# A change to a kernel

A Trainium2 kernel in Tile for eight cores. Each change is traced through the code before it is run; then its result is given, and at the end why.

## The inputs

From the reference program:

~~~python
D_MODEL = 2048
BATCH = 1
SEQ = 256
DEPTH = 1
D_MIX = D_MODEL
DA_WIDTH = D_MIX // 2
DA_HEADS = 8
DA_V_DIM = DA_WIDTH // DA_HEADS
DA_HEAD_DIM = DA_V_DIM // 2
HG_WIDTH = D_MIX - DA_WIDTH
HG_HEADS = 8
HG_V_DIM = HG_WIDTH // HG_HEADS
HG_K_DIM = 128
HG_KEY_WIDTH = HG_HEADS * HG_K_DIM
HG_CHUNK = 64
SPLIT_SIZES = (DA_WIDTH, DA_WIDTH, DA_WIDTH, HG_KEY_WIDTH, HG_KEY_WIDTH, HG_WIDTH, HG_WIDTH)
D_IN = sum(SPLIT_SIZES)
Q_BLOCK = 128
NUM_BUCKETS = 32
MAX_DISTANCE = 128
N_MEM = 256
MEM_HEADS = 4
MEM_HEAD_DIM = D_MODEL // MEM_HEADS
D_FF = 5632
CONV_WIDTH = 3
EPS = 1e-6
kernel_name = "hymba_diffattn_hgrn2_convffn_block"
_drawn_inputs = setup_float32
def setup_float32(seed: int = 0) -> dict:
    key = jax.random.key(0)
    ks = jax.random.split(key, 24)
    f32 = jnp.float32
    def nrm(k, shape, scale):
        return jax.random.normal(k, shape, f32) * scale
    def gain(k, shape):
        return 1.0 + 0.1 * jax.random.normal(k, shape, f32)
    L = DEPTH
    return {
        "x": nrm(ks[0], (BATCH, SEQ, D_MODEL), 1.0),
        "mem": nrm(ks[1], (BATCH, N_MEM, D_MODEL), 1.0),
        "w_in": nrm(ks[2], (L, D_MODEL, D_IN), D_MODEL ** -0.5),
        "w_out": nrm(ks[3], (L, D_MIX, D_MODEL), D_MIX ** -0.5),
        "norm_mix_w": gain(ks[4], (L, D_MODEL)),
        "lam_q1": nrm(ks[5], (L, DA_HEAD_DIM), 0.1),
        "lam_k1": nrm(ks[6], (L, DA_HEAD_DIM), 0.1),
        "lam_q2": nrm(ks[7], (L, DA_HEAD_DIM), 0.1),
        "lam_k2": nrm(ks[8], (L, DA_HEAD_DIM), 0.1),
        "da_subln_w": gain(ks[9], (L, DA_V_DIM)),
        "hg_lb_raw": nrm(ks[10], (L + 1, HG_KEY_WIDTH), 0.5),
        "hg_norm_w": gain(ks[11], (L, HG_V_DIM)),
        "rel_bias": nrm(ks[12], (NUM_BUCKETS, DA_HEADS), 0.5),
        "norm_mem_w": gain(ks[13], (L, D_MODEL)),
        "mem_kv_norm_w": gain(ks[14], (L, D_MODEL)),
        "w_mq": nrm(ks[15], (L, D_MODEL, D_MODEL), D_MODEL ** -0.5),
        "w_mkv": nrm(ks[16], (L, D_MODEL, 2 * D_MODEL), D_MODEL ** -0.5),
        "w_mo": nrm(ks[17], (L, D_MODEL, D_MODEL), D_MODEL ** -0.5),
        "norm_ffn_w": gain(ks[18], (L, D_MODEL)),
        "w_up": nrm(ks[19], (L, D_MODEL, 2 * D_FF), D_MODEL ** -0.5),
        "conv_w": nrm(ks[20], (L, CONV_WIDTH, 2 * D_FF), CONV_WIDTH ** -0.5),
        "conv_b": nrm(ks[21], (L, 2 * D_FF), 0.02),
        "w_down": nrm(ks[22], (L, D_FF, D_MODEL), D_FF ** -0.5),
        "final_norm_w": gain(ks[23], (D_MODEL,)),
    }
def setup_float32(seed=0):
    import zlib
    import numpy as np
    out = dict(_drawn_inputs(seed))
    spreads = {}
    factors = {'lam_q1': 33.6,
     'lam_k2': 2.791,
     'norm_mem_w': 5.917,
     'mem_kv_norm_w': 4.142,
     'conv_b': 13.361}
    for name, (base, spread) in spreads.items():
        noise = np.random.default_rng([zlib.crc32(name.encode()), seed]).standard_normal(out[name].shape)
        drawn = base * np.exp(spread * noise) if base else spread * noise
        out[name] = __import__('jax').numpy.asarray(drawn.astype(out[name].dtype))
    for name, factor in factors.items():
        out[name] = (out[name] * factor).astype(out[name].dtype)
    return out
def setup_inputs():
    return {k: jnp.asarray(v).astype(jnp.bfloat16) for k, v in setup_float32(0).items()}
~~~

## The kernel

This version passes the check below. Parts that the changes do not touch are left out, as marked.

~~~python
import math
import numpy as np
import concourse.bass as bass
from concourse import mybir
BF = mybir.dt.bfloat16
FH = mybir.dt.float16
F32 = mybir.dt.float32
I16 = mybir.dt.int8
ALU = mybir.AluOpType
ACTF = mybir.ActivationFunctionType
AX = mybir.AxisListType
GROUPS = [list(range(8))]
ALL8 = ("core_a", "core_b", "hbm")
D = 2048
EPS = 1e-6
NEG = -1e30
def input_shard_spec():
    return {
        "x": (None, None, ALL8),
        "w_in": (None, None, ALL8),
        "w_out": (None, None, ALL8),
        "w_mo": (None, None, ALL8),
        "w_down": (None, None, ALL8),
        "w_mq": (None, ALL8, None),
        "mem": (None, ALL8, None),
        "rel_bias": (None, ALL8),
        "hg_lb_raw": (None, ALL8),
    }
def t5_bucket_ranges():
    n = np.arange(0, 256)
    nf = np.maximum(n, 1).astype(np.float32)
    large = 16 + (np.log(nf / np.float32(16)) / np.float32(math.log(128 / 16)) * np.float32(16)).astype(np.int32)
    large = np.minimum(large, 31)
    b = np.where(n < 16, n, large)
    out = []
    for k in range(32):
        idx = np.nonzero(b == k)[0]
        if len(idx):
            out.append((k, int(idx[0]), int(idx[-1])))
    return out
def kernel(tc, ins, outs):
    nc = tc.nc
    V, S, P, T, SY = nc.vector, nc.scalar, nc.gpsimd, nc.tensor, nc.sync
    pid = SY.partition_id()
    pidT, pidV, pidS = T.partition_id(), V.partition_id(), S.partition_id()
    baseV = V.compute_val((8 - pidV) * 256)
    offV = [V.compute_val((baseV + i * 256) & 1792) for i in range(8)]
    offT = [T.compute_val((i + (pidT + (i + 1)) // 8) * 256) for i in range(7)]
    sb = tc.alloc_tile_pool(name="sb", bufs=1)
    wk = tc.alloc_tile_pool(name="wk", bufs=2)
    pp = tc.alloc_tile_pool(name="pp", bufs=6, space=bass.MemoryType.PSUM)
    pm = tc.alloc_tile_pool(name="pm", bufs=2, space=bass.MemoryType.PSUM)
    dr = tc.alloc_tile_pool(name="dr", bufs=1, space=bass.MemoryType.DRAM)
    def bank(name, dt=F32):
        return pp.tile([128, 512 if dt == F32 else 1024], dt, name=name, tag="b")
    def mbank(name, dt=F32):
        return pm.tile([128, 512 if dt == F32 else 1024], dt, name=name, tag="m")
    SYNC = mybir.DependencyInfo(mybir.DependencyClass.Sync, mybir.DependencyReason.DATA)
    class Ordered:
        def __enter__(self):
            self.g = tc.manual_schedule(engines={mybir.EngineType.DVE, mybir.EngineType.Activation})
            self.g.__enter__()
        def __exit__(self, *a):
            self.g.__exit__(*a)
    order_pe = tc.manual_schedule(engines={mybir.EngineType.PE, mybir.EngineType.SP})
    order_pe.__enter__()
    def ag(dst, src, stream, pat="R p f -> S p R f", rearrange=False):
        with tc.collective(replica_groups=GROUPS, shared_outs=[dst], sems=1, stream=stream) as cc:
            (recv,) = cc.sems
            kw = {"rearrange": pat} if rearrange else {"repeat": pat}
            inc = cc.remote_dma_broadcast_einops(dst, src, remote_sem=recv, **kw)
            cc.wait_inc(recv, inc, acquire=[dst])
    start = Ordered()
    start.__enter__()
    prA = sb.tile([16, 128], BF, name="prA")
    S.dma_start(out=prA[:], in_=ins["norm_mix_w"][0].rearrange("(k p) -> k p", p=128))
    S.preload_act_table_set("natural_log_exp_and_others")
    chain = []
    gates = {}
    def bulk(out, in_, lag=3, gate=None):
        d = SY.dma_start(out=out, in_=in_)
        if gate is not None:
            gates.setdefault(gate, []).append(d)
        if len(chain) >= lag:
            tc.add_manual_dep(d.ins, chain[-lag].ins.name, SYNC, reason="bounded number of bulk loads in flight")
        chain.append(d)
        return d
    ones_b = sb.tile([128, 128], BF, name="ones_b")
    V.memset(ones_b[:], 1.0)
    pw0 = bank("pw0")
    def raise_clock(*ns):
        for n in ns:
            T.matmul(
                pw0[:, 0 : n * 128].rearrange("p (a b) -> p a b", a=n),
                ones_b[:],
                ones_b[:].unsqueeze(1).broadcast_to([128, n, 128]),
                start=True,
                stop=True,
            )
    raise_clock(4, 4)
    T.matmul(pw0[:, 0:64], ones_b[:], ones_b[:, bass.ds(pidT * 8, 64)], start=True, stop=True)
    raise_clock(2)
    tabr = sb.tile([1, 32], BF, name="tabr")
    S.dma_start(out=tabr[:], in_=ins["rel_bias"].rearrange("b o -> o b"))
    prB = sb.tile([64, 128], BF, name="prB")
    V.memset(prB[:], 0.0)
    prC = sb.tile([32, 128], BF, name="prC")
    V.memset(prC[:], 0.0)
    lam_in = sb.tile([128, 4, 64], BF, name="lam_in")
    xr = sb.tile([128, 2, 256], BF, name="xr")
    fnw = sb.tile([128, 256], BF, name="fnw")
    toep = sb.tile([128, 256], BF, name="toep")
    vecd = dr.tile([1, 384], BF, name="vecd")
    rowB, cwr = {}, {}
    vec = sb.tile([1, 384], BF, name="vec", tag="Rv")
    V.memset(vec[:], NEG)
    V.memset(vec[0:1, bass.ds(pidV * 8, 8)], NEG)
    x_v = ins["x"][0].rearrange("(t p) n -> p t n", p=128)
    ks = [2 * r + kk for kk in range(2) for r in range(8)]
    w_in = sb.tile([128, 16, 896], BF, name="w_in", tag="R28")
    wi_v = ins["w_in"][0].rearrange("(k p) n -> p k n", p=128)
    jm = sb.tile([128, 2 * D], BF, name="jm", tag="R8d")
    mjk, min_ = jm[0:32, 0:D], jm[0:32, D : 2 * D]
    wkvq = sb.tile([128, 12288], BF, name="wkvq", tag="R24")
# ... lines 125 to 128 left out
    w_out = sb.tile([128, 16, 256], BF, name="w_out", tag="R8o")
    wo_v = ins["w_out"][0].rearrange("(k p) n -> p k n", p=128)
    w_mo = sb.tile([128, 16, 256], BF, name="w_mo", tag="R8m")
    wmo_v = ins["w_mo"][0].rearrange("(k p) n -> p k n", p=128)
    w_up = sb.tile([128, 16, 2, 704], BF, name="w_up")
    wu_v = ins["w_up"][0].rearrange("(k p) (s n) -> p k s n", p=128, s=2)
    SY.dma_start(out=xr[:], in_=x_v)
    small = [(prC[0:16], ins["mem_kv_norm_w"][0].rearrange("(k p) -> k p", p=128))]
    small.append((prC[16:17, :], ins["da_subln_w"][0:1]))
    small.append((prC[17:18, :], ins["hg_norm_w"][0:1]))
    small.append((prC[18:20, :], ins["hg_lb_raw"][0:2]))
    for i, nm in enumerate(("norm_mem_w", "norm_ffn_w")):
        small.append(
            (prC[20 + 2 * i : 22 + 2 * i, :], ins[nm][0:1, bass.ds(pid * 256, 256)].rearrange("o (t p) -> (o t) p", p=128))
        )
    for i, nm in enumerate(("lam_q1", "lam_q2", "lam_k1", "lam_k2")):
        small.append((lam_in[:, i, :], ins[nm][0:1].broadcast_to([128, 64])))
    cw_v = ins["conv_w"][0].rearrange("j (s n) -> j s n", s=2)
    cb_v = ins["conv_b"].rearrange("o (s n) -> o s n", s=2)
    for j in range(4):
        src = cw_v[j] if j < 3 else cb_v[0]
        rr = j * 10
        small.append(
            (
                prB[rr : rr + 10, :],
                src[:, bass.ds(pid * 704 + 64, 640)].rearrange("s (t p) -> s t p", p=128),
            )
        )
        for s in range(2):
            cwr[(j, s)] = 128 + rr + s * 5
        rr = 40 + j
        small.append((prB[rr : rr + 1, :].rearrange("o (s n) -> o s n", s=2), src[:, bass.ds(pid * 704, 64)].unsqueeze(0)))
        cwr[(j, "m")] = 128 + rr
    for k in range(16):
        d = SY.dma_start(out=w_in[:, k], in_=wi_v[:, ks[k]])
        if k == 2:
            gates["x"] = [d]
        if k == 3:
            SY.dma_start(out=min_, in_=ins["mem"][0])
        for o_, i_ in small[k : k + 1] if k < 10 else ():
            SY.dma_start(out=o_, in_=i_)
    idb = sb.tile([128, 128], BF, name="idb")
    V.memset(idb[:], 0.0)
    P.affine_select(
        out=idb[:], in_=idb[:], pattern=[[-1, 128]], compare_op=ALU.not_equal, fill=1.0, base=0, channel_multiplier=1
    )
    xT = sb.tile([128, 16, 256], BF, name="xT", tag="R8c")
    xTs = sb.tile([128, 2, 256], BF, name="xTs", tag="R8b")
    xsp = sb.tile([128, 2], F32, name="xsp")
    xsr = sb.tile([128, 8, 2], F32, name="xsr")
    xpt = [mbank("xpt", BF), mbank("xpt", BF)]
    for kk in range(2):
        for t in range(2):
            T.transpose(xpt[kk][:, t * 128 : t * 128 + 128], xr[:, t, kk * 128 : kk * 128 + 128], idb[:])
    pvpA = bank("pvpA", BF)
    T.transpose(pvpA[:, 0:16], prA[:], idb[0:16, 0:16])
    raise_clock(4, 4, 4, 4, 4)
    pvA = sb.tile([128, 16], F32, name="pvA")
    w_inh = w_in[:].bitcast(FH)
    def w_scale(k):
        V.tensor_scalar_mul(w_inh[:, k], w_in[:, k], pvA[:, ks[k] : ks[k] + 1])
    x_done = V.tensor_copy(xTs[:, 0], xpt[0][:, 0:256])
    ag(xT[:, 0:8], xTs[:, 0], "x0")
    for d in gates["x"]:
        tc.add_manual_dep(d.ins, x_done.ins.name, SYNC, reason="after the exchange of x")
    V.tensor_copy(pvA[:], pvpA[:, 0:16])
    w_scale(0)
    x_done = V.tensor_copy(xTs[:, 1], xpt[1][:, 0:256])
    ag(xT[:, 8:16], xTs[:, 1], "x1")
    for t in range(2):
        S.activation(jm[:, 0:256], xr[:, t], ACTF.Square, accum_out=xsp[:, t : t + 1])
    ag(xsr[:], xsp[:], "xs")
    for b, lo, hi in t5_bucket_ranges():
        n = hi - lo + 1
        d = P.tensor_copy(vec[0:1, 255 - hi : 255 - lo + 1], tabr[0:1, b : b + 1].broadcast_to([1, n]))
        tc.add_manual_dep(d.ins, x_done.ins.name, SYNC, reason="after the exchange of x")
    P.dma_start(out=vecd[:], in_=vec[:])
    exb = sb.tile([128, 128], BF, name="exb")
    d = P.memset(exb[:], 0.0)
    tc.add_manual_dep(d.ins, x_done.ins.name, SYNC, reason="after the exchange of x")
    P.affine_select(
        out=exb[:], in_=exb[:], pattern=[[1, 128]], compare_op=ALU.not_equal, fill=1.0, base=-127, channel_multiplier=1
    )
    for h in range(2):
        for t in range(2):
            bulk(wq[:, t, h * 1024 : h * 1024 + 1024], wq_v[:, t, h * 1024 : h * 1024 + 1024])
    for kq in range(4):
        bulk(
            wkv[:, 0, kq * 4 : kq * 4 + 4],
            wkv_v[:, 0, kq * 4 : kq * 4 + 4, bass.ds(pid * 256, 256)],
            gate="proj" if kq > 1 else None,
        )
    bulk(toep[:], bass.AP(vecd.tensor, vecd.offset, [[1, 128], [1, 256]]))
    for kq in range(4):
        bulk(wkv[:, 1, kq * 4 : kq * 4 + 4], wkv_v[:, 1, kq * 4 : kq * 4 + 4, bass.ds(pid * 256, 256)])
    late = small[10:]
    for kq in range(4):
        bulk(w_out[:, kq * 4 : kq * 4 + 4], wo_v[:, kq * 4 : kq * 4 + 4])
        SY.dma_start(out=late[kq][0], in_=late[kq][1])
    up_loads = [(448, 704, s, k0, 4) for s in range(2) for k0 in range(0, 16, 4)]
    up_loads += [(0, 448, s, k0, 2) for s in range(2) for k0 in range(0, 16, 2)]
    def load_up():
        up_gates = {1: "lg0", 3: "lg", 6: "p0", 8: "x2s", 10: "x2"}
        for i, (lo, hi, s, k0, nk_) in enumerate(up_loads):
            bulk(
                w_up[:, k0 : k0 + nk_, s, lo:hi],
                wu_v[:, k0 : k0 + nk_, s, bass.ds(pid * 704 + lo, hi - lo)],
                lag=3 if i < 8 else 6,
                gate=up_gates.get(i),
            )
    for kq in range(4):
        bulk(w_mo[:, kq * 4 : kq * 4 + 4], wmo_v[:, kq * 4 : kq * 4 + 4], gate={2: "mix0", 3: "mix"}.get(kq))
        SY.dma_start(out=late[4 + kq][0], in_=late[4 + kq][1])
    load_up()
    SY.dma_start(
        out=fnw[:],
        in_=ins["final_norm_w"].rearrange("(o n) -> o n", o=1)[:, bass.ds(pid * 256, 256)].broadcast_to([128, 256]),
    )
    idh = sb.tile([128, 128], FH, name="idh")
    V.tensor_copy(idh[:], idb[:])
    epsc = sb.tile([128, 1], F32, name="epsc")
    V.memset(epsc[:], EPS)
    mhalf = sb.tile([128, 1], F32, name="mhalf")
    V.memset(mhalf[:], -0.5)
    levels = [64, 32, 16, 8, 4, 2, 1]
    mats = sb.tile([128, 9, 128], BF, name="mats")
    d = S.copy(mats[:], ones_b[:].unsqueeze(1).broadcast_to([128, 9, 128]))
    tc.add_manual_dep(d.ins, x_done.ins.name, SYNC, reason="after the exchange of x")
    masks = {}
    for b in levels[3:]:
        masks[b] = sb.tile([128, 128], I16, name=f"mask{b}")
    def aff(ap, pattern, op, base, cm):
        P.affine_select(out=ap, in_=ap, pattern=pattern, compare_op=op, fill=0.0, base=base, channel_multiplier=cm)
    aff(mats[:, 0], [[-1, 128]], ALU.is_gt, 0, 1)
    aff(mats[:, 8], [[1, 128]], ALU.is_ge, 0, -1)
    for li, b in enumerate(levels):
        n = 64 // b
        mv = mats[:, li + 1].rearrange("p (n t b) -> p n t b", t=2, b=b)
        lo, hi = mv[:, :, 0], mv[:, :, 1]
        aff(lo, [[-2 * b, n], [-1, b]], ALU.is_gt, 0, 1)
# ... lines 269 to 271 left out
    mdiag = sb.tile([128, 128], I16, name="mdiag")
    V.tensor_copy(mdiag[:], idh[:])
    pvB = sb.tile([128, 64], F32, name="pvB")
    pvC = sb.tile([128, 32], F32, name="pvC")
    def load_pvB():
        pvpB = mbank("pvpB", BF)
        T.transpose(pvpB[:, 0:64], prB[:], idb[0:64, 0:64])
        V.tensor_copy(pvB[:], pvpB[:, 0:64])
    def load_pvC():
        pvpC = mbank("pvpC", BF)
        T.transpose(pvpC[:, 0:32], prC[:], idb[0:32, 0:32])
        V.tensor_copy(pvC[:], pvpC[:, 0:32])
    def col(i):
        return pvC[:, i : i + 1] if i < 128 else pvB[:, i - 128 : i - 127]
    def rstd_from(ss, n, name, act=False):
        r = wk.tile(list(ss.shape), F32, name=name, tag=name)
        V.tensor_scalar(r[:], ss, 1.0 / n, EPS, op0=ALU.mult, op1=ALU.add)
        if act:
            S.activation(r[:], r[:], ACTF.Ln)
            S.activation(r[:], r[:], ACTF.Exp, scale=-0.5)
        else:
            P.tensor_tensor(r[:], r[:], mhalf[:, 0:1].broadcast_to(list(ss.shape)), op=ALU.pow)
        return r
    def warm(n):
        pw = mbank("pw")
        for _ in range(n):
            T.matmul(pw[:], idb[:], mats[:, 0:4].rearrange("p a b -> p (a b)"), start=True, stop=True)
    snd = sb.tile([128, 2048], FH, name="snd", tag="R8a")
    pj = [bank(f"pj{i}") for i in range(4)]
    def proj(k):
        for i in range(7):
            T.matmul(
                pj[i // 2][:, (i % 2) * 256 : (i % 2) * 256 + 256],
                w_inh[:, k, i * 128 : i * 128 + 128],
                xT[:, k],
                start=(k == 0 and i % 2 == 0),
                stop=(k == 15),
                skip_group_check=True,
            )
    for k in range(3):
        if k:
            w_scale(k)
        proj(k)
    w_scale(3)
    for k in range(4, 10):
        w_scale(k)
    for k in range(3, 6):
        proj(k)
    load_pvC()
    nmr = sb.tile([128, 2], F32, name="nmr")
    V.tensor_scalar_mul(nmr[:], pvC[:, 20:22], 512.0**-0.5)
    mr = sb.tile([32, 1], F32, name="mr")
    S.activation(mjk, min_, ACTF.Square, accum_out=mr[:])
    S.activation(mr[:], mr[:], ACTF.Ln, scale=1.0 / D, bias=epsc[0:32])
    S.activation(mr[:], mr[:], ACTF.Exp, scale=-0.5)
    xss = sb.tile([128, 2], F32, name="xss")
    V.tensor_reduce(xss[:], xsr[:].rearrange("p r t -> p t r"), AX.X, ALU.add)
    S.activation(xss[:], xss[:], ACTF.Ln, scale=1.0 / D, bias=epsc[:])
    S.activation(xss[:], xss[:], ACTF.Exp, scale=-0.5)
    lb = sb.tile([128, 4], F32, name="lb")
    V.tensor_sub(lb[:, 0:1], col(19), col(18))
    S.activation(lb[:, 1:2], lb[:, 0:1], ACTF.Exp)
    w_scale(10)
    m16 = min_.bitcast(FH)
    V.tensor_scalar_mul(m16, min_, mr[:])
    lamt = sb.tile([128, 2, 64], F32, name="lamt")
    V.tensor_mul(lamt[:], lam_in[:, 0:2], lam_in[:, 2:4])
    lams = sb.tile([128, 4], F32, name="lams")
    V.tensor_reduce(lams[:, 0:2], lamt[:], AX.X, ALU.add)
    S.activation(lams[:, 0:2], lams[:, 0:2], ACTF.Exp)
    w_scale(11)
    for k in range(6, 10):
        proj(k)
# ... lines 345 to 347 left out
    mS = sb.tile([128, 16, 32], FH, name="mS", tag="Rv")
# ... lines 349 to 353 left out
    mT = sb.tile([128, 8, 16, 32], FH, name="mT", tag="R8b")
    ag(mT[:].rearrange("p r k n -> p r (k n)"), mS[:].rearrange("p k n -> p (k n)"), "mem")
    for b in levels[3:]:
        d = P.memset(masks[b][:], 0)
        tc.add_manual_dep(d.ins, mem_done.ins.name, SYNC, reason="after the exchange of the memory")
# ... lines 359 to 364 left out
    for k in range(12, 16):
        w_scale(k)
    def diag(r, name):
        dg = sb.tile([128, 2, 256], BF, name=name, tag="R1a")
        rh = sb.tile([128, 2], BF, name=name + "h")
        V.tensor_copy(rh[:], r[:])
        rl = sb.tile([128, 2], F32, name=name + "l")
        V.tensor_sub(rl[:], r[:], rh[:])
        for t in range(2):
            o = t * 128
            V.tensor_scalar_mul(dg[:, 0, o : o + 128], idh[:], r[:, t : t + 1])
            S.mul(dg[:, 1, o : o + 128], idh[:], rl[:, t : t + 1])
        return dg
    def rows(dst, dg):
        for i in range(2):
            T.matmul(dst, ones_b[:], dg[:, i], start=(i == 0), stop=(i == 1))
    xdg = diag(xss, "xdg")
    R1 = sb.tile([128, 256], F32, name="R1", tag="R1b")
    KO = 12
    for k in range(10, KO):
        proj(k)
    for ii in ((0, 1), (2, 3), (4, 5), (6,)):
        for i in ii:
            for k in range(KO, 16):
                T.matmul(
                    pj[i // 2][:, (i % 2) * 256 : (i % 2) * 256 + 256],
                    w_inh[:, k, i * 128 : i * 128 + 128],
                    xT[:, k],
                    start=False,
                    stop=(k == 15),
                    skip_group_check=True,
                )
            if i == 1:
                pR1 = mbank("pR1")
                rows(pR1[:, 0:256], xdg)
                V.tensor_copy(R1[:], pR1[:, 0:256])
                V.memset(snd[:, bass.ds(offV[7], 256)], 0.0)
        for i in ii:
            snd_done = V.tensor_mul(
                snd[:, bass.ds(offV[i], 256)], pj[i // 2][:, (i % 2) * 256 : (i % 2) * 256 + 256], R1[:]
            )
    wqT = sb.tile([128, 16, 256], BF, name="wqT", tag="R8c")
    for g in range(4):
        pt = (bank if g > 1 else mbank)("wqp", BF)
        for k in range(4):
            for t in range(2):
# ... lines 411 to 414 left out
                )
        (V.tensor_copy if g > 1 else S.copy)(wqT[:, g * 4 : g * 4 + 4].rearrange("p a b -> p (a b)"), pt[:])
    V.tensor_scalar_add(lb[:, 1:2], lb[:, 1:2], 1.0)
    V.reciprocal(lb[:, 2:3], lb[:, 1:2])
    V.tensor_scalar(lb[:, 3:4], lb[:, 2:3], -1.0, 1.0, op0=ALU.mult, op1=ALU.add)
    V.tensor_scalar_mul(lb[:, 0:1], lb[:, 3:4], -1.0)
    lbv, oml, noml = lb[:, 2:3], lb[:, 3:4], lb[:, 0:1]
    sub8 = sb.tile([128, 1], F32, name="sub8")
# ... lines 423 to 425 left out
    nlam = lams[:, 3:4]
    start.__exit__(None, None, None)
    rc = sb.tile([128, 2048], FH, name="rc", tag="R4")
    ag(
        rc[:].rearrange("p (r f) -> p r f", r=8),
        snd[:].rearrange("p (r f) -> p r f", r=8),
# ... lines 432 to 435 left out
    for d in gates["proj"]:
        tc.add_manual_dep(d.ins, snd_done.ins.name, SYNC, reason="after the exchange of the projection")
    heads = Ordered()
    heads.__enter__()
    kvs = sb.tile([128, 4, 256], FH, name="kvs", tag="R2")
    kvx = sb.tile([128, 5, 2048], FH, name="kvx", tag="R28")
# ... lines 442 to 444 left out
    Asb = sb.tile([128, 2, 1024], FH, name="Asb")
    def kv_send(s):
        ag(kva[:, s], kvs[:, 2 * s : 2 * s + 2].rearrange("p a b -> p (a b)"), f"kv{s}")
    def kv_proj(s):
        pk = mbank("pk")
        for k in range(16):
            for ct in range(2):
# ... lines 452 to 459 left out
                if ct == 1 and k == 15:
                    def out():
                        if s == 0:
                            S.copy(kvs[:, 0:2].rearrange("p a b -> p (a b)"), pk[:])
                            kv_send(0)
                        else:
                            held["v"] = vt = sb.tile([128, 512], FH, name="vt", tag="R1a")
                            V.tensor_copy(vt[:], pk[:])
                    pend.append(out)
                yield 1
    def mem_work():
        yield from kv_proj(0)
        yield from kv_proj(1)
        for dt in range(2):
            for hp in range(2):
                pa = (bank if dt else mbank)("pa")
                for hh in range(2):
                    h = hp * 2 + hh
                    for i in range(4):
# ... lines 479 to 486 left out
                        if hh == 1 and i == 3:
                            if hp:
                                pend.append(
                                    lambda dt=dt, pa=pa: S.mul(Asb[:, dt, 512:1024], pa[:], nmr[:, dt : dt + 1])
                                )
                            else:
                                pend.append(
                                    lambda dt=dt, pa=pa: V.tensor_scalar_mul(Asb[:, dt, 0:512], pa[:], nmr[:, dt : dt + 1])
# ... lines 495 to 497 left out
    def flush():
        while pend:
            pend.pop(0)()
    def fill(n):
        flush()
        for _ in range(n):
            if len(pend) > 1 or next(mw, 0) == 0:
                return
    pq, ph, pvi, pg = bank("pq"), bank("ph"), bank("pvi"), bank("pg")
    fill(12)
# ... lines 508 to 514 left out
    qz = sb.tile([128, 2, 256], FH, name="qz")
    d = P.memset(qz[:], 0.0)
    tc.add_manual_dep(d.ins, mem_done.ins.name, SYNC, reason="after the exchange of the memory")
    kT = sb.tile([128, 256], FH, name="kT")
    q16 = sb.tile([128, 256], FH, name="q16")
    vi = sb.tile([128, 2, 2, 128], FH, name="vi")
    def inv1pexp_a(src, name):
        e = wk.tile([128, 256], F32, name=name + "e", tag="f1k", bufs=5)
        S.activation(e[:], src, ACTF.Exp, scale=-1.0)
        return e
    def inv1pexp_b(e):
        V.tensor_scalar(e[:], e[:], 1.0, 1e18, op0=ALU.add, op1=ALU.min)
        S.activation(e[:], e[:], ACTF.Ln)
        S.activation(e[:], e[:], ACTF.Exp, scale=-1.0)
    fr = inv1pexp_a(ph[:, 256:512], "f")
    S.mul(qz[0:64, 0], pq[0:64, 0:256], 0.125)
    V.tensor_scalar(fr[:], fr[:], 1.0, 1e18, op0=ALU.add, op1=ALU.min)
    S.mul(qz[64:128, 1], pq[64:128, 0:256], 0.125)
    V.tensor_copy(kT[:], pq[:, 256:512])
# ... lines 534 to 536 left out
    lf = sb.tile([128, 256], FH, name="lf")
    S.activation(lf[:], fr[:], ACTF.Ln, scale=oml, bias=lbv)
    k16 = sb.tile([128, 256], FH, name="k16")
    P.tensor_scalar(k16[:], fr[:], noml, oml, op0=ALU.mult, op1=ALU.add)
    nk = [128, 256]
    lg = []
# ... lines 543 to 552 left out
    lft = sb.tile([128, 256], FH, name="lft")
    Ah = sb.tile([128, 3, 128], FH, name="Ah")
    d = P.memset(Ah[:], 0.0)
    tc.add_manual_dep(d.ins, mem_done.ins.name, SYNC, reason="after the exchange of the memory")
    def gram(dst, lhs, rhs):
        for blk in range(2):
            T.matmul(
                dst[:, blk * 128 : blk * 128 + 128],
                lhs[:, blk * 128 : blk * 128 + 128],
                rhs[:, blk * 128 : blk * 128 + 128],
                start=True,
                stop=True,
            )
    mx = sb.tile([128, 4], F32, name="mx")
    sm = sb.tile([128, 4], F32, name="sm")
    ex = sb.tile([128, 2, 2, 256], FH, name="ex")
    aa = sb.tile([128, 2, 256], FH, name="aa")
    aTs = sb.tile([128, 3, 128], FH, name="aTs")
    def soft_max(qb):
        n = nk[qb]
        V.tensor_reduce(
            mx[:, qb * 2 : qb * 2 + 2],
            lg[qb][:, 0 : 2 * n].rearrange("p (m n) -> p m n", m=2),
            AX.X,
            ALU.max,
            negate=True,
        )
    def soft_exp(qb):
        n = nk[qb]
        for m in range(2):
            i = qb * 2 + m
            S.activation(
                ex[:, qb, m, 0:n], lg[qb][:, m * n : m * n + n], ACTF.Exp, bias=mx[:, i : i + 1], accum_out=sm[:, i : i + 1]
            )
    def soft_b(qb):
        n = nk[qb]
        rs = wk.tile([128, 2], F32, name="rs", tag="rs")
        V.reciprocal(rs[:], sm[:, qb * 2 : qb * 2 + 2])
        r1 = wk.tile([128, 1], F32, name="r1", tag="r1")
        V.tensor_mul(r1[:], rs[:, 1:2], nlam)
        tmp = wk.tile([128, 256], F32, name="atmp", tag="f1k", bufs=5)
        V.tensor_scalar_mul(tmp[:, 0:n], ex[:, qb, 1, 0:n], r1[:])
        V.scalar_tensor_tensor(aa[:, qb, 0:n], ex[:, qb, 0, 0:n], rs[:, 0:1], tmp[:, 0:n], ALU.mult, ALU.add)
    lv = [128] + levels
    ees = []
    def decay(g):
        pdd = bank("pdd")
        pv4 = pdd[:].rearrange("p (l b t) -> p l b t", l=2, b=2)
        for blk in range(2):
            lw = lft[:, blk * 128 : blk * 128 + 128]
            if g == 0 and blk == 1:
                T.matmul(pv4[:, 0, 1], lw, mats[:, 8], start=True, stop=True)
                T.matmul(pv4[:, 1, 1], lw, mats[:, 1], start=True, stop=True)
            else:
                T.matmul(pv4[:, :, blk], lw, mats[:, 2 * g : 2 * g + 2], start=True, stop=True)
        ee = wk.tile([128, 2, 256], FH, name="ee", tag="h1k", bufs=5)
        S.activation(ee[:].rearrange("p a b -> p (a b)"), pdd[:], ACTF.Exp)
        ees.append(ee)
    kqa = sb.tile([128, 2, 256], FH, name="kqa", tag="R1a")
    kqb = sb.tile([128, 2, 256], FH, name="kqb", tag="R1b")
    kqc = sb.tile([128, 2, 2, 256], FH, name="kqc", tag="R2s")
    kqs, pls = {0: kqa, 1: kqb, 2: kqc[:, 0], 3: kqc[:, 1]}, {}
    def level_mul(g, eng):
        kqg = kqs[g]
        for l2 in range(2):
            b = lv[2 * g + l2]
            eev = ees[g][:, l2].rearrange("p (n t b) -> p n t b", t=2, b=b)
            kqv = kqg[:, l2].rearrange("p (n t b) -> p n t b", t=2, b=b)
            kv_ = k16[:].rearrange("p (n t b) -> p n t b", t=2, b=b)
            qv_ = q16[:].rearrange("p (n t b) -> p n t b", t=2, b=b)
            eng.tensor_mul(kqv[:, :, 0], kv_[:, :, 0], eev[:, :, 0])
            eng.tensor_mul(kqv[:, :, 1], qv_[:, :, 1], eev[:, :, 1])
    def level_gram(g):
        pl = bank("pl")
        for l2 in range(2):
            kq = kqs[g][:, l2]
            if lv[2 * g + l2] == 128:
                T.matmul(pl[:, 0:128], kq[:, 0:128], kq[:, 128:256], start=True, stop=True)
            else:
                gram(pl[:, l2 * 256 : l2 * 256 + 256], kq, kq)
        pls[g] = pl
    def level_out(g):
        for l2 in range(2):
            b = lv[2 * g + l2]
            plv = pls[g][:, l2 * 256 : l2 * 256 + 256].rearrange("p (a b) -> p a b", a=2)
            if b == 128:
                S.copy(Ah[:, 2], plv[:, 0])
            elif b >= 16:
                for o in range(0, 128, 2 * b):
                    S.copy(Ah[o : o + b, 0:2, o + b : o + 2 * b], plv[o : o + b, :, o + b : o + 2 * b])
            else:
                V.copy_predicated(Ah[:, 0:2], masks[b][:].unsqueeze(1).broadcast_to([128, 2, 128]), plv)
    mixs = sb.tile([128, 512], FH, name="mixs", tag="Rv")
    mixall = sb.tile([128, 2, 8, 256], FH, name="mixall", tag="R8a")
    rro = {}
    def head_sq(i, po):
        sqo = wk.tile([128, 256], BF, name="sqo", tag="sqo")
        S.activation(sqo[:], po[:, 0:256], ACTF.Square)
        return sqo
    def head_sum(i, sqo):
        pso = bank("pso")
        T.matmul(pso[:, 0:256], ones_b[:], sqo[:], start=True, stop=True)
        rr_ = wk.tile([128, 256], F32, name="rro", tag="f1k", bufs=5)
        S.activation(rr_[:], pso[:, 0:256], ACTF.Ln, scale=1.0 / 128, bias=epsc[:])
        S.activation(rr_[:], rr_[:], ACTF.Exp, scale=-0.5)
        rro[i] = rr_
    def head_send(i, src, w):
        o = i * 256
        last = V.scalar_tensor_tensor(mixs[:, o : o + 256], src, w, rro[i][:], ALU.mult, ALU.mult)
        ag(mixall[:, i], mixs[:, o : o + 256], f"mix{i}")
        return last
    soft_max(0)
    ge = inv1pexp_a(pg[:, 0:256], "g")
    V.tensor_copy(lft[:], tb[:, 0:256])
    soft_exp(0)
    soft_max(1)
    V.tensor_scalar(ge[:], ge[:], 1.0, 1e18, op0=ALU.add, op1=ALU.min)
    V.tensor_copy(vi[:].rearrange("p t a b -> p (t a b)"), pvi[:])
    fill(6)
# ... lines 672 to 721 left out
    sg = sb.tile([128, 256], F32, name="sg")
# ... lines 723 to 725 left out
    for d in gates["mix0"]:
        tc.add_manual_dep(d.ins, mix_done.ins.name, SYNC, reason="after the first exchange of the heads")
    og = wk.tile([128, 256], F32, name="og", tag="f1k", bufs=5)
# ... lines 729 to 735 left out
    for d in gates["mix"]:
        tc.add_manual_dep(d.ins, mix_done.ins.name, SYNC, reason="after the exchange of the heads")
# ... lines 738 to 740 left out
    flush()
    heads.__exit__(None, None, None)
    mid = Ordered()
    mid.__enter__()
    x12 = sb.tile([128, 2, 512], F32, name="x12", tag="R4")
    x1f, x2f = x12[:, 0], x12[:, 1]
    x1h = sb.tile([128, 512], FH, name="x1h")
    x1w = sb.tile([128, 512], FH, name="x1w")
    sq1 = sb.tile([128, 512], BF, name="sq1", tag="sq")
# ... lines 750 to 771 left out
    def x1_evac(t):
        o = t * 256
        done = V.tensor_copy(x1h[:, o : o + 256], pxs[t][:, 0:256])
        S.activation(sq1[:, o : o + 256], pxs[t][:, 0:256], ACTF.Square)
        S.copy(x1f[:, o : o + 256], pxs[t][:, 0:256])
        return done
    def x1_weigh(t):
        for dt in range(2):
            o = t * 256 + dt * 128
            S.mul(x1w[:, o : o + 128], x1f[:, o : o + 128], col(22 + dt))
    lgs = sb.tile([128, 2, 8, 128], FH, name="lgs", tag="R8d")
    st1 = sb.tile([64, 2, 8], F32, name="st1")
    st1r = sb.tile([64, 2, 8], F32, name="st1r")
# ... lines 785 to 801 left out
    def sum1(t):
        ps = mbank("ps1")
        for q in range(2):
            for dt in range(2):
                o = t * 256 + dt * 128 + q * 64
                T.matmul(ps[0:64, q : q + 1], sq1[:, o : o + 64], ones_b[:, 0:1], start=(dt == 0), stop=(dt == 1))
        V.tensor_copy(
            st1[:, t].rearrange("p (h q) -> p h q", q=2), ps[0:64, 0:2].unsqueeze(1).broadcast_to([64, 4, 2])
        )
        ag(st1r[:, t].unsqueeze(2), st1[:, t].unsqueeze(2), f"st1{t}", "R p S f -> S p R f", True)
    lgrv = kvx[:, 4].rearrange("p (t r f) -> p t r f", t=2, r=8)
    def logits_send(t):
        for hp in range(2):
            done = (S.copy if hp == 0 else V.tensor_copy)(
                lgs[:, t, hp * 4 : hp * 4 + 4].rearrange("p a b -> p (a b)"), pLs[(t, hp)][:]
            )
        ag(lgrv[:, t], lgs[:, t], f"lg{t}", "R p S f -> S p R f", True)
        return done
    Bsb = sb.tile([128, 4, 512], FH, name="Bsb")
    pbs = {}
    def b_head(h, kts=(0, 1)):
        pb = pbs[h] if h in pbs else (bank if h % 2 else mbank)("pb")
        for kt in kts:
            for i in range(4):
# ... lines 826 to 835 left out
    def b_out(h):
        pb = pbs[h]
        (V.tensor_copy if h == 1 else S.copy)(Bsb[:, h], pb[:])
    for t in range(2):
        x1_mm(t, 0, (0, 1))
# ... lines 841 to 848 left out
    for d in gates["lg0"]:
        tc.add_manual_dep(d.ins, x1h_done.ins.name, SYNC, reason="after the first exchange of the logits")
# ... lines 851 to 856 left out
    for d in gates["lg"]:
        tc.add_manual_dep(d.ins, lgs_done.ins.name, SYNC, reason="after the exchange of the logits")
    pTa = sb.tile([128, 2, 8, 128], FH, name="pTa", tag="R8c")
    pTs = sb.tile([128, 2, 128], FH, name="pTs")
    sx = {}
    def soft_sum(t):
        pl2 = sx[t] = bank("pl2")
        for kt in range(2):
            for r in range(8):
                T.matmul(
                    pl2[0:64, kt * 128 : kt * 128 + 128],
                    lgrv[:, t, r, kt * 64 : kt * 64 + 64],
                    idh[:],
                    start=(r == 0),
                    stop=(r == 7),
                )
    rs1s = {}
    def rs1_of(t):
        ss1 = sb.tile([64, 1], F32, name=f"ss1{t}")
        V.tensor_reduce(ss1[:], st1r[:, t], AX.X, ALU.add)
        S.activation(ss1[:], ss1[:], ACTF.Ln, scale=1.0 / D, bias=epsc[0:64])
        S.activation(ss1[:], ss1[:], ACTF.Exp, scale=-0.5)
        rs1s[t] = ss1
    def soft_row(t):
        pl2, rs1 = sx[t], rs1s[t]
        mx1 = sb.tile([64, 2], F32, name=f"mx1{t}")
        V.tensor_reduce(mx1[:, 0:1], pl2[0:64, 0:256], AX.X, ALU.max, negate=True)
        V.tensor_mul(mx1[:, 1:2], mx1[:, 0:1], rs1[:])
        pe = wk.tile([64, 256], FH, name="pe", tag="h1k", bufs=5)
        sm1 = sb.tile([64, 1], F32, name=f"sm1{t}")
        last = S.activation(pe[:], pl2[0:64, 0:256], ACTF.Exp, bias=mx1[:, 1:2], scale=rs1[:], accum_out=sm1[:])
        return pe, sm1, last
    def soft_norm(t, pe, sm1):
        rm1 = sb.tile([64, 1], F32, name=f"rm1{t}")
        V.reciprocal(rm1[:], sm1[:])
        pn = wk.tile([64, 256], FH, name="pn", tag="h1k", bufs=5)
        V.tensor_scalar_mul(pn[:], pe[:], rm1[:])
        return pn
    def soft_send(t, pn):
        pTp = bank("pTp", FH)
        for kt in range(2):
            T.transpose(pTp[:, kt * 64 : kt * 64 + 64], pn[:, kt * 128 : kt * 128 + 128], idh[0:64, 0:64])
        done = V.tensor_copy(pTs[:, t], pTp[:, 0:128])
        ag(pTa[:, t], pTs[:, t], f"p{t}")
        return done
    x2w = sb.tile([128, 512], FH, name="x2w")
    x2a = sb.tile([128, 2, 2, 8, 128], FH, name="x2a", tag="R8b")
    px2s = {}
    def x2_send(t):
# ... lines 906 to 916 left out
        for dt in range(2):
            o = dt * 128
            done = V.scalar_tensor_tensor(
# ... lines 920 to 923 left out
                ALU.mult,
                ALU.add,
            )
            ag(x2a[:, t, dt], x2w[:, t * 256 + o : t * 256 + o + 128], f"x2{t}{dt}")
        return done
    def x2_full(t):
        o = t * 256
        for dt in range(2):
            V.tensor_add(
                x2f[:, o + dt * 128 : o + dt * 128 + 128], px2s[t][dt][:, 0:128], x1f[:, o + dt * 128 : o + dt * 128 + 128]
            )
        S.activation(sq2[:, o : o + 256], x2f[:, o : o + 256], ACTF.Square)
    def sum2():
        for t in range(2):
            o = t * 256
            for dt in range(2):
                T.matmul(
                    ps2[:, t : t + 1], sq2[:, o + dt * 128 : o + dt * 128 + 128], ones_b[:, 0:1], start=(dt == 0), stop=(dt == 1)
                )
        return V.tensor_copy(st2[:], ps2[:, 0:2])
    wmx = sb.tile([128, 16, 2, 64], BF, name="wmx", tag="R8a")
    conv = {}
    def wmx_copy(s_):
        d = V.tensor_copy(wmx[:, :, s_], w_up[:, :, s_, 0:64])
        tc.add_manual_dep(
            d.ins,
            conv["vec"].ins.name,
            mybir.DependencyInfo(mybir.DependencyClass.NoSync, mybir.DependencyReason.DATA),
            reason="the tile before the mixed one",
        )
    rs1_of(0)
# ... lines 955 to 964 left out
    for d in gates["p0"]:
        tc.add_manual_dep(d.ins, sent.ins.name, SYNC, reason="after the exchange of the probabilities")
# ... lines 967 to 975 left out
    tc.add_manual_dep(
        silu_set.ins,
        last_exp.ins.name,
        mybir.DependencyInfo(mybir.DependencyClass.NoSync, mybir.DependencyReason.DATA),
        reason="the last exponential",
    )
    sq2 = sb.tile([128, 512], BF, name="sq2", tag="sq")
    st2 = sb.tile([128, 2], F32, name="st2")
# ... lines 984 to 987 left out
    for d in gates["x2s"]:
        tc.add_manual_dep(d.ins, sent.ins.name, SYNC, reason="after the exchange of x2")
    x2_full(1)
    mid.__exit__(None, None, None)
    wd = sb.tile([128, 44, 256], BF, name="wd", tag="R24")
    wd_v = ins["w_down"][0].rearrange("(r f) n -> r f n", r=8)
    for par in range(2):
        bulk(
            wd[par * 64 : par * 64 + 64, 40:44],
            wd_v[par::2, 0:64].rearrange("r p n -> p r n"),
        )
    wd5 = wd[:, 0:40].rearrange("p (t r) n -> p t r n", r=8)
    for t in (4, 3, 2, 1, 0):
        for h in range(2):
            bulk(wd5[:, t, h * 4 : h * 4 + 4], wd_v[h * 4 : h * 4 + 4, 64 + t * 128 : 192 + t * 128].rearrange("r p n -> p r n"))
    x2h = sb.tile([128, 512], FH, name="x2h")
    P.tensor_copy(x2h[:], x2f)
    pus = {}
    def up_mm(key, lhs, ts):
        if key not in pus:
            pus[key] = bank("pu")
        for dt in range(2):
            for r in range(8):
                if len(ts) == 2:
                    dst, src = pus[key][:, 0:256], x2a[:, :, dt, r]
                else:
                    t = ts[0]
                    dst, src = pus[key][:, t * 128 : t * 128 + 128], x2a[:, t, dt, r]
                T.matmul(dst, lhs(2 * r + dt), src, start=(dt + r == 0), stop=(dt + r == 8), skip_group_check=True)
    def up_out(key, idx):
        pu = pus[key]
        ub = wk.tile([128, 258], FH, name="ub", tag="ub", bufs=3)
        P.memset(ub[:, 0:2], 0.0)
        V.tensor_mul(ub[:, 2:258], pu[:, 0:256], R2[:])
        c1 = wk.tile([128, 256], F32, name="c1", tag="f1k", bufs=5)
        conv["last"] = S.activation(c1[:], ub[:, 2:258], ACTF.Identity, bias=col(idx[3]), scale=col(idx[2]))
        c2 = wk.tile([128, 256], F32, name="c2", tag="f1k", bufs=5)
        conv["vec"] = V.scalar_tensor_tensor(c2[:], ub[:, 1:257], col(idx[1]), c1[:], ALU.mult, ALU.add)
        return ub, c2
    order = [4, 3, 2, 1, 0]
    def lhs_of(key):
        if key == "m":
            return lambda kt: wmx[:, kt].rearrange("p s n -> p (s n)")
        s_, t_ = key
        return lambda kt: w_up[:, kt, s_, 64 + t_ * 128 : 192 + t_ * 128]
    def up_tile(key, idx):
        if key not in pus:
            up_mm(key, lhs_of(key), (0, 1))
        return up_out(key, idx)
    gall = sb.tile([128, 5, 8, 256], FH, name="gall", tag="R28")
    gm = sb.tile([64, 8, 256], FH, name="gm", tag="R8d")
    gmp = sb.tile([128, 4, 256], FH, name="gmp")
# ... lines 1040 to 1042 left out
    up_mm(first[1], lhs_of(first[1]), (0,))
    x2_done = sum2()
    st2r = sb.tile([128, 8, 2], F32, name="st2r")
    ag(st2r[:], st2[:], "st2")
    for d in gates["x2"]:
        tc.add_manual_dep(d.ins, x2_done.ins.name, SYNC, reason="after the exchange of x2")
    ss2 = sb.tile([128, 2], F32, name="ss2")
    V.tensor_reduce(ss2[:], st2r[:].rearrange("p r t -> p t r"), AX.X, ALU.add)
    rs2 = rstd_from(ss2[:], D, "rs2")
    for key in first[2:]:
# ... lines 1053 to 1058 left out
    R2 = sb.tile([128, 256], F32, name="R2", tag="R1b")
# ... lines 1060 to 1063 left out
    def side_a(i):
        t = order[i]
        ia = [cwr[(j, 0)] + t for j in range(4)]
        ub, c2 = up_tile((0, t), ia)
        ca = wk.tile([128, 256], F32, name="ca", tag="f1k", bufs=5)
        V.scalar_tensor_tensor(ca[:], ub[:, 0:256], col(ia[0]), c2[:], ALU.mult, ALU.add)
        sas[i] = sa = wk.tile([128, 256], FH, name="sa", tag="h1k", bufs=5)
        S.activation(sa[:], ca[:], ACTF.Silu)
    def side_b(i):
        t = order[i]
        ib = [cwr[(j, 1)] + t for j in range(4)]
        ub, c2 = up_tile((1, t), ib)
        cb = wk.tile([128, 256], FH, name="cb", tag="cb")
        V.scalar_tensor_tensor(cb[:], ub[:, 0:256], col(ib[0]), c2[:], ALU.mult, ALU.add)
        gts = wk.tile([128, 256], FH, name="gts", tag="gts", bufs=4)
        V.tensor_mul(gts[:], sas[i][:], cb[:])
        ag(gall[:, t], gts[:], f"g{i}")
    def mixed():
        ub, c2 = up_tile("m", idx)
        ca = wk.tile([128, 256], F32, name="cam", tag="f1k", bufs=5)
        V.scalar_tensor_tensor(ca[0:64], ub[0:64, 0:256], col(idx[0])[0:64], c2[0:64], ALU.mult, ALU.add)
        cb = wk.tile([64, 256], FH, name="cbm", tag="cb")
        V.scalar_tensor_tensor(cb[:], ub[64:128, 0:256], col(idx[0])[64:128], c2[64:128], ALU.mult, ALU.add)
        sa = wk.tile([128, 256], FH, name="sa", tag="h1k", bufs=5)
        S.activation(sa[0:64], ca[0:64], ACTF.Silu)
        gts = sb.tile([64, 256], FH, name="gtm")
        V.tensor_mul(gts[:], sa[0:64], cb[:])
        ag(gm[:], gts[:], "gm")
    for i in range(2):
        side_a(i)
# ... lines 1094 to 1105 left out
    def parts(t):
        if t == 0:
            return [(pd0[:, 0:256], 0, 256)]
        return [(pd1[c][:, 0:128], c * 128, c * 128 + 128) for c in range(2)]
    def down_x2(t, dst, c0, c1):
        for dt in range(c0 // 128, (c1 + 127) // 128):
            a0, a1 = max(c0, dt * 128), min(c1, dt * 128 + 128)
            T.matmul(
                dst[:, a0 - c0 : a1 - c0],
                x2h[:, t * 256 + dt * 128 : t * 256 + dt * 128 + 128],
                idh[:, a0 - dt * 128 : a1 - dt * 128],
                start=(a0 == c0),
                stop=False,
                skip_group_check=True,
            )
    def down_mixed(t, dst, c0, c1):
        for q in range(4):
            T.matmul(
                dst,
                gmp[:, q, t * 128 : t * 128 + 128],
                wd[:, 40 + q, c0:c1],
                start=False,
                stop=False,
                skip_group_check=True,
            )
    def down(t, i, dst, c0, c1):
        ft = order[i]
        for r in range(8):
            T.matmul(
                dst,
                gall[:, ft, r, t * 128 : t * 128 + 128],
                wd[:, ft * 8 + r, c0:c1],
                start=False,
                stop=(i == 4 and r == 7),
                skip_group_check=True,
            )
# ... lines 1142 to 1156 left out
    x3w = sb.tile([128, 2, 256], FH, name="x3w")
    xf = sb.tile([128, 2, D], FH, name="xf", tag="R8o")
    xf0 = xf[:, 0].rearrange("p (r n) -> p r n", r=8)
    xf1 = xf[:, 1].rearrange("p (r n) -> p r n", r=8)
    st3 = sb.tile([128, 3], F32, name="st3")
    st3r0 = sb.tile([128, 8, 1], F32, name="st3r0")
    st3r1 = sb.tile([128, 8, 2], F32, name="st3r1")
    ot = sb.tile([128, 2, D], BF, name="ot", tag="R8m")
    o_v = outs[0][0].rearrange("(t p) n -> p t n", p=128)
    def square3(t, c0, c1, i):
        jk = wk.tile([128, 256], F32, name="j3", tag="f1k", bufs=5)
        S.activation(jk[:, 0 : c1 - c0], (pd1[i - 1] if t else pd0)[:, 0 : c1 - c0], ACTF.Square, accum_out=st3[:, i : i + 1])
    def weigh3(t, c0, c1):
        return V.tensor_mul(x3w[:, t, c0:c1], (pd1[min(c0, 1)] if t else pd0)[:, 0 : c1 - c0], fnw[:, c0:c1])
    def fin_rs(t, src):
        ss3 = sb.tile([128, 1], F32, name=f"ss3{t}")
        V.tensor_reduce(ss3[:], src.rearrange("p r c -> p (r c)"), AX.X, ALU.add)
        S.activation(ss3[:], ss3[:], ACTF.Ln, scale=1.0 / D, bias=epsc[:])
        S.activation(ss3[:], ss3[:], ACTF.Exp, scale=-0.5)
        return ss3
    def fin_out(t, rs3):
        ov, xv = ot[:, t].rearrange("p (r n) -> p r n", r=8), (xf1 if t else xf0)
        S.mul(ov[:, 6:8], xv[:, 6:8], rs3[:])
        for r in (0, 2, 4):
            V.tensor_scalar_mul(ov[:, r : r + 2], xv[:, r : r + 2], rs3[:])
        return [
            q.dma_start(out=o_v[:, t, r * 256 : r * 256 + 512], in_=ot[:, t, r * 256 : r * 256 + 512])
            for r, q in ((0, SY), (2, SY), (4, SY), (6, S if t else SY))
        ]
    with Ordered():
        ln_set = S.preload_act_table_set("natural_log_exp_and_others")
        tc.add_manual_dep(
# ... lines 1189 to 1211 left out
~~~

## The check

Each version is built for the chip and then run in the instruction-level simulator with its race detector on. The run must end, and the outputs must be finite and agree with the reference within bounds. A version can fail by a data race, a semaphore race, a deadlock, NaN or inf, wrong values, a read of memory that it has not written, or a refusal by the build. The simulator fills memory that was never written with NaN and refuses most reads of bytes that still belong to an earlier tile. Tile gives a tile its slot at its first write; tiles of one tag take their slots in the order in which the code first writes them, while other ready work may be reordered; a deadlock over slots is found when the kernel is built.

## Change 1, to the kernel above

~~~diff
--- before.py
+++ after.py
@@ -99,7 +99,7 @@
             )
     raise_clock(4, 4)
     T.matmul(pw0[:, 0:64], ones_b[:], ones_b[:, bass.ds(pidT * 8, 64)], start=True, stop=True)
-    raise_clock(2)
+    raise_clock(2, 4, 1)
     tabr = sb.tile([1, 32], BF, name="tabr")
     S.dma_start(out=tabr[:], in_=ins["rel_bias"].rearrange("b o -> o b"))
     prB = sb.tile([64, 128], BF, name="prB")
@@ -160,22 +160,25 @@
         small.append((prB[rr : rr + 1, :].rearrange("o (s n) -> o s n", s=2), src[:, bass.ds(pid * 704, 64)].unsqueeze(0)))
         cwr[(j, "m")] = 128 + rr
     for k in range(16):
-        d = SY.dma_start(out=w_in[:, k], in_=wi_v[:, ks[k]])
-        if k == 2:
-            gates["x"] = [d]
-        if k == 3:
+        bulk(w_in[:, k], wi_v[:, ks[k]], gate="x" if k == 3 else None)
+        if k == 7:
             SY.dma_start(out=min_, in_=ins["mem"][0])
-        for o_, i_ in small[k : k + 1] if k < 10 else ():
+        for o_, i_ in small[k - 4 : k - 3] if 4 <= k < 14 else ():
             SY.dma_start(out=o_, in_=i_)
     idb = sb.tile([128, 128], BF, name="idb")
     V.memset(idb[:], 0.0)
     P.affine_select(
         out=idb[:], in_=idb[:], pattern=[[-1, 128]], compare_op=ALU.not_equal, fill=1.0, base=0, channel_multiplier=1
     )
-    xT = sb.tile([128, 16, 256], BF, name="xT", tag="R8c")
-    xTs = sb.tile([128, 2, 256], BF, name="xTs", tag="R8b")
-    xsp = sb.tile([128, 2], F32, name="xsp")
-    xsr = sb.tile([128, 8, 2], F32, name="xsr")
+    xTt = sb.tile([128, 4128], BF, name="xTt", tag="R8c")
+    xT0 = xTt[:, 0:2048].rearrange("p (r n) -> p r n", r=8)
+    xT1 = xTt[:, 2048:4128].rearrange("p (r n) -> p r n", r=8)
+    xsr = xTt[:].bitcast(F32)[:, 1024:2064].rearrange("p (r n) -> p r n", r=8)[:, :, 128:130]
+    xTs0 = sb.tile([128, 256], BF, name="xTs0")
+    xTs1 = sb.tile([128, 260], BF, name="xTs1", tag="R1b")
+    xsp = xTs1[:].bitcast(F32)[:, 128:130]
+    def xT(k):
+        return xT1[:, k - 8, 0:256] if k >= 8 else xT0[:, k]
     xpt = [mbank("xpt", BF), mbank("xpt", BF)]
     for kk in range(2):
         for t in range(2):
@@ -187,17 +190,18 @@
     w_inh = w_in[:].bitcast(FH)
     def w_scale(k):
         V.tensor_scalar_mul(w_inh[:, k], w_in[:, k], pvA[:, ks[k] : ks[k] + 1])
-    x_done = V.tensor_copy(xTs[:, 0], xpt[0][:, 0:256])
-    ag(xT[:, 0:8], xTs[:, 0], "x0")
+    x_done = V.tensor_copy(xTs0[:], xpt[0][:, 0:256])
+    ag(xT0, xTs0[:], "x0")
     for d in gates["x"]:
         tc.add_manual_dep(d.ins, x_done.ins.name, SYNC, reason="after the exchange of x")
     V.tensor_copy(pvA[:], pvpA[:, 0:16])
     w_scale(0)
-    x_done = V.tensor_copy(xTs[:, 1], xpt[1][:, 0:256])
-    ag(xT[:, 8:16], xTs[:, 1], "x1")
     for t in range(2):
         S.activation(jm[:, 0:256], xr[:, t], ACTF.Square, accum_out=xsp[:, t : t + 1])
-    ag(xsr[:], xsp[:], "xs")
+    for k in range(1, 4):
+        w_scale(k)
+    x2_done = V.tensor_copy(xTs1[:, 0:256], xpt[1][:, 0:256])
+    ag(xT1, xTs1[:], "x1")
     for b, lo, hi in t5_bucket_ranges():
         n = hi - lo + 1
         d = P.tensor_copy(vec[0:1, 255 - hi : 255 - lo + 1], tabr[0:1, b : b + 1].broadcast_to([1, n]))
@@ -205,7 +209,7 @@
     P.dma_start(out=vecd[:], in_=vec[:])
     exb = sb.tile([128, 128], BF, name="exb")
     d = P.memset(exb[:], 0.0)
-    tc.add_manual_dep(d.ins, x_done.ins.name, SYNC, reason="after the exchange of x")
+    tc.add_manual_dep(d.ins, x2_done.ins.name, SYNC, reason="after the exchange of x")
     P.affine_select(
         out=exb[:], in_=exb[:], pattern=[[1, 128]], compare_op=ALU.not_equal, fill=1.0, base=-127, channel_multiplier=1
     )
@@ -253,7 +257,7 @@
     levels = [64, 32, 16, 8, 4, 2, 1]
     mats = sb.tile([128, 9, 128], BF, name="mats")
     d = S.copy(mats[:], ones_b[:].unsqueeze(1).broadcast_to([128, 9, 128]))
-    tc.add_manual_dep(d.ins, x_done.ins.name, SYNC, reason="after the exchange of x")
+    tc.add_manual_dep(d.ins, x2_done.ins.name, SYNC, reason="after the exchange of x")
     masks = {}
     for b in levels[3:]:
         masks[b] = sb.tile([128, 128], I16, name=f"mask{b}")
@@ -303,16 +307,13 @@
             T.matmul(
                 pj[i // 2][:, (i % 2) * 256 : (i % 2) * 256 + 256],
                 w_inh[:, k, i * 128 : i * 128 + 128],
-                xT[:, k],
+                xT(k),
                 start=(k == 0 and i % 2 == 0),
                 stop=(k == 15),
                 skip_group_check=True,
             )
     for k in range(3):
-        if k:
-            w_scale(k)
         proj(k)
-    w_scale(3)
     for k in range(4, 10):
         w_scale(k)
     for k in range(3, 6):
@@ -325,7 +326,7 @@
     S.activation(mr[:], mr[:], ACTF.Ln, scale=1.0 / D, bias=epsc[0:32])
     S.activation(mr[:], mr[:], ACTF.Exp, scale=-0.5)
     xss = sb.tile([128, 2], F32, name="xss")
-    V.tensor_reduce(xss[:], xsr[:].rearrange("p r t -> p t r"), AX.X, ALU.add)
+    V.tensor_reduce(xss[:], xsr.rearrange("p r t -> p t r"), AX.X, ALU.add)
     S.activation(xss[:], xss[:], ACTF.Ln, scale=1.0 / D, bias=epsc[:])
     S.activation(xss[:], xss[:], ACTF.Exp, scale=-0.5)
     lb = sb.tile([128, 4], F32, name="lb")
@@ -389,7 +390,7 @@
                 T.matmul(
                     pj[i // 2][:, (i % 2) * 256 : (i % 2) * 256 + 256],
                     w_inh[:, k, i * 128 : i * 128 + 128],
-                    xT[:, k],
+                    xT(k),
                     start=False,
                     stop=(k == 15),
                     skip_group_check=True,
~~~

### Trace

**Step 1. The hunks in order.**
- `raise_clock(2, 4, 1)`: two more matmuls into PSUM tile `pw0`.
- `w_in` loads go through `bulk` (lag 3). The "x" gate moves from k=2 to k=3, `mem` from k=3 to k=7, and small loads to k=4..13.
- `xT` (R8c, 8192 B) becomes `xTt` (R8c, 8256 B) with views `xT0`, `xT1`, `xsr`. `xTs` (R8b) becomes `xTs0` (own tag, 512 B) and `xTs1` (R1b, 520 B). `xsp` becomes a view of `xTs1`.
- Exchange "xs" is removed and its data rides in "x1". `w_scale(1..3)` moves ahead of the second copy, which is now named `x2_done`.
- The `exb` and `mats` manual dependencies now name `x2_done`.
- `proj` and the later matmul loop read `xT(k)`. The `xss` reduction reads the `xsr` view.

**Step 2. Clock matmuls.** For n=4 the output is `pw0[:, 0:512]`, exactly one bank of fp32. For n=1 it is columns 0:128, with the moving operand broadcast to [128,1,128]. All carry `start=True, stop=True`, sit on PE in order, and read `ones_b`, written by `V.memset(ones_b[:], 1.0)`. No printed line reads `pw0`. These are legal.

**Step 3. Does the load chain close a cycle?** Trips: k=0,1,2 find `len(chain)` 0,1,2, so no dependency is added. k=3 depends on k=0 and, through the gate, on `x_done`. k=4 depends on k=1, k=8 on k=5, k=15 on k=12. SP is in manual order, so everything after k=3 waits for `x_done`.

`x_done` needs `xpt[0]`. That needs `xr` (loaded on SP before the loop) and `idb` (V memset, then P select). V's earlier work is memsets of `ones_b`, `prB`, `prC`, `vec`, `idb`. `raise_clock` needs only `ones_b`. None of these waits on an SP load issued at or after k=3.

Next on V come `pvA` (from `prA`, loaded on the Scalar queue), `w_scale(0)`, and `w_scale(1..3)`. `w_scale(3)` waits for load k=3, which waits for `x_done`, already earlier on V. `x2_done` follows. The edges run one way.

**Step 4. Gate dictionary.** `gates.setdefault("x", []).append(d)` at k=3 leaves one entry before `for d in gates["x"]` reads it. `bulk` and `chain` are defined above the loop. The first three of the later `wq` loads now chain on k=13, 14 and 15, whose own manual dependencies name only earlier loads.

**Step 5. Small-load indices.** `small` holds 1 + 3 + 2 + 4 = 10 entries, then 4×2 = 8. At k=4 the slice is `small[0:1]`, at k=8 `small[4:5]`, at k=13 `small[9:10]`. All ten are issued once, and `late = small[10:]` still has eight, used as `late[0..7]`. `load_pvC` comes after `proj(5)` and is ordered behind the `prC` loads by tile dependencies. `prC` is cleared first on V, with nothing behind it in this chain.

**Step 6. `mem` at k=7.** `min_` is `jm[0:32, 2048:4096]`. The moved load is first read by the Square producing `mr`. The junk output `jm[:, 0:256]` is disjoint. Scalar's wait there is on an SP DMA that needs nothing Scalar does later.

**Step 7. Geometry of the packed buffer.** `xTt` has 4128 elements: 2048 for `xT0` (8×256) and 2080 for `xT1` (8×260). As fp32 it has 2064 words. Words 1024:2064 are 1040 = 8×130, starting at byte 4096, the start of `xT1`. Words 128:130 of slot r are bytes 512..519, which are bf16 elements 256..259. On the sender, `xTs1` is 260 bf16 = 130 words, and `xsp` is words 128:130, the same bytes. All offsets are multiples of 4, since the slot pitch is 520 = 4×130, so the fp32 views meet element alignment.

**Step 8. Is every byte sent written?** `V.tensor_copy(xTs1[:, 0:256], ...)` writes bytes 0..511. The two Squares write `xsp[:, 0:1]` and `[:, 1:2]`, bytes 512..519. `ag(xT1, xTs1[:], "x1")` follows all three and reads the whole tile, so it needs both Scalar's and Vector's writes. Nothing unwritten is sent.

**Step 9. Readers.** For k=0 and 7, `xT(k)` is `xT0[:, k]`. For k=8 it is `xT1[:, 0, 0:256]`, for k=15 `xT1[:, 7, 0:256]`. `ks[8+r] = 2r+1`, and slot r came from `xpt[1]` of rank r (kk=1), so weights and rows still pair. `xss` reduces [128,2,8] over r as before, and its bytes lie inside the acquired `xT1`. The removed "xs" wait is replaced by that of "x1".

**Step 10. Could the bf16 transport of fp32 sums raise NaN?** The low halves of some sums, seen as bf16, can have NaN patterns. Source and destination are both bf16, so no cast is made, and the only arithmetic reader uses the fp32 view. PE and the copy stop at element 256. The Trainium skill's DMA page ("DMA: Bandwidth & Descriptors") treats a cast as arising from differing dtypes, or from a float32r destination. Whether the simulator judges moved bytes by dtype is not settled by a printed line, so this remains a residual risk.

**Step 11. Tag rotation.** R1b holds `xTs1`, then `R1`, 1024 B. `R1` is first written after k=15 of tile i=1, which already needs "x1" received. Its slot waits for the local send to finish, and the send needs nothing from V later. R8b now begins with `mT`, removing a tenant. R8c's next tenant `wqT` is written after the last `xT(k)` and `xsr` reads, all upstream.

**Step 12. Space.** Growth is 64 + 512 − 32 (`xsp`) − 64 (`xsr`) = 480 B. Adding after the change:
- Large slots: R28 28672, R24 24576, `w_up` 45056, R8d/R8o/R8m/R8a/R8b 40960, R8c 8256, R4 4096, `Asb` 4096, `Bsb` 4096 = 159808.
- `x3w`, `x1h`, `x1w`, sq, `x2w`, `x2h` 6144.
- `mats`, masks, `mdiag`, four 256 B matrices 3968.
- `pr*`, `lam_in`, `xr`, `fnw`, `toep`, Rv 4352.
- `pv*`, `lamt` 960.
- R1a, R1b, R2, R2s 6144.
- `qz` through `Ah` 5376.
- `ex`, `aa`, `aTs`, `sg`, `pTs`, `gmp`, `gtm` 7936.
- `wk` large tags 15968.
- `xTs0` 512.
- Small tiles at 32 B granularity about 1408.

The sum is about 212576, against about 212,800 (the skill's SBUF page gives roughly 208 KiB usable). About 250 B remain for printed tiles. Left-out lines may hold further tiles, so the total cannot be closed. No printed line exceeds the limit.

**Step 13. Relaxed and moved dependencies.** The `vec` copies now follow the first copy. They still need `tabr` and the `vec` memsets, which tile tracking orders. `exb` (Pool) and `mats` (Scalar) wait for `x2_done`. The Squares precede `mats` on Scalar, and `x2_done` needs neither. The later `x2_done = sum2()` rebinding occurs after both uses.

**Step 14. Weighing.** No printed line gives a certain fault. The riskiest new access is the fp32 `xsr` read inside the bf16 message, closed by `ag(xT1, xTs1[:], "x1")` covering those bytes with writes from both engines. Residual risks are the narrow space margin and dtype-sensitive checking of moved bytes. The forecast is that it passes.

Verdict before the run: it passes the check (chance of passing: 77 in 100).

### Result

The version produced NaN or inf.

~~~text
concourse.bass_interp.WorkerFailure: Worker process crashed during simulation: 4 (exit code 1), 6 (exit code 1)
Worker 4 raised bass_rust.NonfiniteError: xTs1_277 has 2 nan elements, 0.006009615384615385%
(The other workers' errors are in this exception's `raised`, and on stderr.)
~~~

## Trying a fix

Step 10 left this open. `xTs1` holds 128 × 260 = 33280 bf16 elements, and 2/33280 is the printed 0.0060096%: two fp32 halves in elements 256 to 259 look like NaN. Declaring both message buffers F32 cures sender and receiver alike; finite bf16 pairs remain finite words.

~~~diff
--- before.py
+++ after.py
@@ -171,13 +171,16 @@
         out=idb[:], in_=idb[:], pattern=[[-1, 128]], compare_op=ALU.not_equal, fill=1.0, base=0, channel_multiplier=1
     )
-    xTt = sb.tile([128, 4128], BF, name="xTt", tag="R8c")
-    xT0 = xTt[:, 0:2048].rearrange("p (r n) -> p r n", r=8)
-    xT1 = xTt[:, 2048:4128].rearrange("p (r n) -> p r n", r=8)
-    xsr = xTt[:].bitcast(F32)[:, 1024:2064].rearrange("p (r n) -> p r n", r=8)[:, :, 128:130]
-    xTs0 = sb.tile([128, 256], BF, name="xTs0")
-    xTs1 = sb.tile([128, 260], BF, name="xTs1", tag="R1b")
-    xsp = xTs1[:].bitcast(F32)[:, 128:130]
+    xTt = sb.tile([128, 2064], F32, name="xTt", tag="R8c")
+    xT0 = xTt[:, 0:1024].rearrange("p (r n) -> p r n", r=8)
+    xT1 = xTt[:, 1024:2064].rearrange("p (r n) -> p r n", r=8)
+    xsr = xT1[:, :, 128:130]
+    xTb = xTt[:].bitcast(BF)
+    xTb0 = xTb[:, 0:2048].rearrange("p (r n) -> p r n", r=8)
+    xTb1 = xTb[:, 2048:4128].rearrange("p (r n) -> p r n", r=8)
+    xTs0 = sb.tile([128, 128], F32, name="xTs0")
+    xTs1 = sb.tile([128, 130], F32, name="xTs1", tag="R1b")
+    xsp = xTs1[:, 128:130]
     def xT(k):
-        return xT1[:, k - 8, 0:256] if k >= 8 else xT0[:, k]
+        return xTb1[:, k - 8, 0:256] if k >= 8 else xTb0[:, k]
     xpt = [mbank("xpt", BF), mbank("xpt", BF)]
     for kk in range(2):
@@ -191,5 +194,5 @@
     def w_scale(k):
         V.tensor_scalar_mul(w_inh[:, k], w_in[:, k], pvA[:, ks[k] : ks[k] + 1])
-    x_done = V.tensor_copy(xTs0[:], xpt[0][:, 0:256])
+    x_done = V.tensor_copy(xTs0[:].bitcast(BF), xpt[0][:, 0:256])
     ag(xT0, xTs0[:], "x0")
     for d in gates["x"]:
@@ -201,5 +204,5 @@
     for k in range(1, 4):
         w_scale(k)
-    x2_done = V.tensor_copy(xTs1[:, 0:256], xpt[1][:, 0:256])
+    x2_done = V.tensor_copy(xTs1[:].bitcast(BF)[:, 0:256], xpt[1][:, 0:256])
     ag(xT1, xTs1[:], "x1")
     for b, lo, hi in t5_bucket_ranges():
~~~

Each fp32 word of the message is now either a true sum or two finite bf16 values, whose upper half sets a finite exponent. Byte sizes, offsets and slots stay the same: 8256, 512 and 520. The new risk is the fp32-to-bf16 `bitcast`, opposite in direction to the earlier one, and a later fault hidden by the early stop. Both weigh little against a direct cure. Chance of passing: 83 in 100.

The patched version passed the check.

The run confirms that the check accepts these bytes as fp32; the patched version was not run on a chip. The three tiles were retyped together, so none is proven alone. "cures sender and receiver alike" claims too much: the message names only `xTs1`, and the same bytes move as before, so the patch quiets the check by declaring the sums' true type. It gives up no part of the change.

## Why change 1 failed

Here the simulator tested the data that the send of `xTs1` reads for NaN under the dtype of the view it is read through, although nothing computes in it; the runs do not separate the tile's dtype from the access's. Before the change `xsp` and `xsr` were F32 tiles with their own exchange, "xs".

On a chip the bytes should arrive unchanged: source and destination are both bf16, the Trainium skill's "DMA: Bandwidth & Descriptors" ties a cast to differing dtypes, and the sums' only reader uses the fp32 view (not run).

The trace in hindsight. Step 10 reached the cause and let it go. It answered the NaN patterns with the absence of a cast and "the only arithmetic reader uses the fp32 view". That argues about the chip's arithmetic, not about a check whose stated failures include NaN or inf.

It called the rest a residual risk and did not count the odds. A bf16 NaN needs eight exponent bits all ones and a nonzero mantissa, about 1 in 256 for mantissa bits taken as random. With 128×2 = 256 low halves per core, about one is expected on each of eight cores, so a NaN somewhere is nearly certain if moves are checked.

Step 14 then called the fp32 `xsr` read the riskiest access and took `ag(xT1, xTs1[:], "x1")` to close it. That line does rule out unwritten bytes, but its own read of them as bf16 was the riskier access and likely exposed them. The 77 gave such an event the weight of a residual.

The byte geometry in step 7 holds, and the patched version keeps it. The thin space margin of step 12 stopped neither build.

To carry over. When a change packs fp32 results into a bf16 tile by bitcast and then sends the tile under its bf16 type, count how many low halves can form a bf16 NaN or inf, because this simulator rejects them even where no arithmetic reads them as bf16.
